# A change to a kernel

A Trainium2 kernel in raw Bass. Each change is traced through the code before it is run; then its result is given, and at the end why.

## The inputs

From the reference program:

~~~python
D_MODEL = 1024
BATCH = 1
SEQ = 512
DEPTH = 2
DEC_BATCH = 8
DEC_SEQ = 16
PAST_LEN = 512
CHUNK = 64
WINDOW = 128
N_WIN_CHUNKS = WINDOW // CHUNK
HEAD_DIM = 64
HEADS_A = 8
KV_HEADS_A = 2
GROUP = HEADS_A // KV_HEADS_A
SWA_SCALE = HEAD_DIM ** -0.5
HEADS_B = 8
Q_LORA = 384
KV_LORA = 128
NOPE_DIM = 64
ROPE_DIM = 32
V_DIM = 64
MLA_SCALE = (NOPE_DIM + ROPE_DIM) ** -0.5
ROPE_THETA = 10000.0
Q_BLOCK = 128
IN_SPLITS = (HEADS_A * HEAD_DIM, KV_HEADS_A * HEAD_DIM, KV_HEADS_A * HEAD_DIM, Q_LORA, KV_LORA, ROPE_DIM)
IN_W = sum(IN_SPLITS)
NUM_BUCKETS = 32
MAX_DIST = 128
D_FF = 2816
CONV_W = 3
ALPHA = (2 * DEPTH) ** 0.25
BETA = (8 * DEPTH) ** -0.25
LN_EPS = 1e-5
RMS_EPS = 1e-6
kernel_name = 'hybrid_swa_mla_convglu_stream_step'
f32 = jnp.float32
_drawn_inputs = setup_inputs
def setup_inputs(seed: int = 0) -> dict:
    key = jax.random.key(seed)
    ks = iter(jax.random.split(key, 32))
    def nrm(shape, scale):
        return jax.random.normal(next(ks), shape, f32) * scale
    L = DEPTH
    return {
        'x_prompt': nrm((BATCH, SEQ, D_MODEL), 1.0),
        'x_sample': nrm((DEC_BATCH, DEC_SEQ, D_MODEL), 1.0),
        'cache_swa_k': nrm((L, DEC_BATCH, WINDOW, KV_HEADS_A, HEAD_DIM), 1.0),
        'cache_swa_v': nrm((L, DEC_BATCH, WINDOW, KV_HEADS_A, HEAD_DIM), 1.0),
        'cache_mla_ckv': nrm((L, DEC_BATCH, PAST_LEN, KV_LORA), 1.0),
        'cache_mla_krope': nrm((L, DEC_BATCH, PAST_LEN, ROPE_DIM), 1.0),
        'state_conv': nrm((L, DEC_BATCH, CONV_W - 1, D_FF), 1.0),
        'rel_bias': nrm((NUM_BUCKETS, HEADS_A), 0.5),
        'w_in': nrm((L, D_MODEL, IN_W), D_MODEL ** -0.5),
        'attn_sinks': nrm((L, HEADS_A), 1.0),
        'q_norm': 1.0 + nrm((L, Q_LORA), 0.02),
        'w_uq': nrm((L, Q_LORA, HEADS_B, NOPE_DIM + ROPE_DIM), Q_LORA ** -0.5),
        'kv_norm': 1.0 + nrm((L, KV_LORA), 0.02),
        'w_uk': nrm((L, KV_LORA, HEADS_B, NOPE_DIM), KV_LORA ** -0.5),
        'w_uv': nrm((L, KV_LORA, HEADS_B, V_DIM), KV_LORA ** -0.5),
        'w_proj_a': nrm((L, HEADS_A * HEAD_DIM, D_MODEL), (HEADS_A * HEAD_DIM) ** -0.5),
        'w_proj_b': nrm((L, HEADS_B * V_DIM, D_MODEL), (HEADS_B * V_DIM) ** -0.5),
        'w_gate': nrm((L, D_MODEL, 2 * D_MODEL), D_MODEL ** -0.5),
        'b_gate': nrm((L, 2 * D_MODEL), 0.02),
        'w_out': nrm((L, D_MODEL, D_MODEL), D_MODEL ** -0.5 * BETA),
        'ln1_g': 1.0 + nrm((L, D_MODEL), 0.02),
        'ln1_b': nrm((L, D_MODEL), 0.02),
        'w_up': nrm((L, D_MODEL, 2 * D_FF), D_MODEL ** -0.5),
        'conv_w': nrm((L, CONV_W, D_FF), CONV_W ** -0.5),
        'conv_b': nrm((L, D_FF), 0.02),
        'w_down': nrm((L, D_FF, D_MODEL), D_FF ** -0.5 * BETA),
        'ln2_g': 1.0 + nrm((L, D_MODEL), 0.02),
        'ln2_b': nrm((L, D_MODEL), 0.02),
    }
def setup_inputs(seed=0):
    import zlib
    import numpy as np
    out = dict(_drawn_inputs(seed))
    spreads = {}
    factors = {'cache_mla_ckv': 2.826,
     'cache_mla_krope': 5.388,
     'rel_bias': 3.221,
     'attn_sinks': 8.0,
     'q_norm': 8.0,
     'kv_norm': 2.977,
     'b_gate': 8.0,
     'conv_b': 8.0}
    for name, (base, spread) in spreads.items():
        noise = np.random.default_rng([zlib.crc32(name.encode()), seed]).standard_normal(out[name].shape)
        drawn = base * np.exp(spread * noise) if base else spread * noise
        out[name] = __import__('jax').numpy.asarray(drawn.astype(out[name].dtype))
    for name, factor in factors.items():
        out[name] = (out[name] * factor).astype(out[name].dtype)
    return out
~~~

## The kernel

This version passes the check below. Parts that the changes do not touch are left out, as marked.

~~~python
from contextlib import ExitStack
import numpy as np
import concourse.bass as bass
from concourse import mybir
F32 = mybir.dt.float32
F32R = mybir.dt.float32r
ALU = mybir.AluOpType
ACT = mybir.ActivationFunctionType
AX = mybir.AxisListType.X
P = 128
DEPTH, D, SEQ, NREQ, TDEC, PAST, CHUNK, WINDOW = 2, 1024, 512, 8, 16, 512, 64, 128
TS = NREQ * TDEC
T = SEQ + TS
HT = T // 2
KD = D // P
HEADS, GROUPS, HD = 8, 2, 64
GH = HEADS // GROUPS
QL, KVL, ROPE, NOPE, VD = 384, 128, 32, 64, 64
KQ = QL // P
DFF, CW = 2816, 3
NF = DFF // P
F1, F2 = 12, 10
BUCKETS = 32
ALPHA = (2 * DEPTH) ** 0.25
SWA_SCALE = HD ** -0.5
MLA_SCALE = (NOPE + ROPE) ** -0.5
LN_EPS, RMS_EPS = 1e-5, 1e-6
NEG = -(2.0 ** 100)
NB = SEQ // P
WB = WINDOW + P
SKEYS = WINDOW + TDEC
BKEYS = PAST + TDEC
REL = 2 * P + WINDOW
PITCH = HEADS * REL
Z_W = [2048, 2048, 1024, 2048, 2048, 2048]
UQ_W = [1536, 1536]
SLAB_W = (Z_W + UQ_W + [2048] * KD + [2048] * 4 + [2048] * 4 + [2048] * F1 + [F1 * P] * KD + [2048] * F2 + [F2 * P] * KD)
NS = len(SLAB_W)
S_UQ = len(Z_W)
S_GATE = S_UQ + len(UQ_W)
S_PROJ = S_GATE + KD
S_OUT = S_PROJ + 4
# ... lines 43 to 47 left out
H_GP = S_GATE
NS_HOST = NS + 4
J_CQ, J_CKV, J_KR, J_QA0, J_SCQ, J_SCKV, J_QA2, J_KA, J_VA = 0, 3, 4, 5, 7, 8, 9, 11, 12
J_WUK, J_KN, J_NOPE, J_ROPE, J_LAT, J_V, J_TOK = 13, 14, 18, 22, 26, 27, 31
J_UV = 34
J_PROJ = J_UV + 1
J_OUT = J_PROJ + 2 * KD
# ... lines 55 to 58 left out
NJ = J_DN2 + KD + 3
JC = 3
def before_norm(job0, k):
    return job0 + k + (k >= 2)
J_SHIFT, J_SUM, J_SQUARES = 2, KD + 1, KD + 2
USERS = ([(0, 1), (2, 3), (4, 4), (5, 6), (9, 10), (11, 12), (J_NOPE + 3,) * 2, (J_ROPE + 3,) * 2]
# ... lines 65 to 68 left out
def half_slab(s, half):
    w = SLAB_W[s % NS]
    return slice(w // 2, w) if half else slice(0, w // 2)
V_CW, V_CB, V_BG = 0, CW * NF, (CW + 1) * NF
V_G1 = V_BG + 2 * KD
V_B1, V_G2, V_B2 = V_G1 + KD, V_G1 + 2 * KD, V_G1 + 3 * KD
V_QN = V_G1 + 4 * KD
V_KVN = V_QN + KQ
NV = V_KVN + 1
UNITS = [("Ap", i, g) for i in range(NB) for g in range(GH // 2)] + [("As", r, 0) for r in range(NREQ)]
# ... lines 79 to 83 left out
NU = len(UNITS)
BS_UNIT = [u for u, x in enumerate(UNITS) if x[0] == "Bs"]
AS_LAST = max(u for u, x in enumerate(UNITS) if x[0] == "As")
NG = 4 * KD
assert 2 * NG == 4 + 3 * NU // 2
def halves_behind(u, step):
    n = 3 * u + step
    return [] if n % 2 else [4 + n // 2]
def gate_ends(g):
    return divmod(4 * g - 6, 3)
def quarter_at_scores(u):
    return 0 if u < 2 else 2 * (4 + (3 * (u - 2) + 2) // 2)
def build(nc, inp, out):
    ctx = ExitStack()
    with ctx:
        def sb(name, shape, dt=F32):
            return ctx.enter_context(nc.sbuf_tensor(name, shape, dt))
# ... lines 101 to 123 left out
        def place(name, at, shape, dt=F32):
            size = int(np.prod(shape[1:]))
            used[0] = max(used[0], at + size)
            with ExitStack() as s:
                if at:
                    s.enter_context(nc.sbuf_tensor("below_" + name, [P, at], F32))
                return s.enter_context(nc.sbuf_tensor(name, shape, dt))
# ... lines 131 to 138 left out
        KB = NOPE + ROPE + NB
# ... lines 140 to 198 left out
        EXT = 2 + SEQ + NREQ * (TDEC + 2)
        NC_ = EXT - 2
# ... lines 201 to 209 left out
        ctx.enter_context(nc.sbuf_tensor("arena", [P, used[0]], F32))
        ps = ctx.enter_context(nc.psum_tensor("ps", [P, 8, 512], F32))
        def sem(name):
            return ctx.enter_context(nc.semaphore(name))
        raw_loaded = [sem("raw_loaded0"), sem("raw_loaded1")]
        raw_free, whi_ready, wlo_ready = sem("raw_free"), sem("whi_ready"), sem("wlo_ready")
        job_done, job_taken = sem("job_done"), sem("job_taken")
# ... lines 217 to 241 left out
        def by_half(name):
            return [sem(name + "0"), sem(name + "1")]
# ... lines 244 to 256 left out
        N_STORE = 7
        KF = KD - 2
        N_PAR = 11
        N_ROWS = 11
        gate_dram = nc.dram_tensor("gate_logits", (2 * KD, P, T), F32).ap()
        mask_dram = nc.dram_tensor("mask_rows", (2, NB, SEQ), F32).ap()
        table_dram = nc.dram_tensor("bias_table", (P * (PITCH + 1),), F32).ap()
        def cols(a):
            return slice(a * HT, (a + 1) * HT)
        def halves(ap):
            return ap.rearrange("p (a n) -> p a n", a=2)
        def pair(n, parts=slice(0, P)):
            k = 2 * (n % 4)
            return ps[parts, k:k + 2, 0:HT]
        def one(n, a):
            return ps[:, 2 * (n % 4) + a, 0:HT]
        def flat(bank, n, parts=slice(0, P)):
            return ps[parts, bank:bank + 2, :].rearrange("p a n -> p (a n)")[:, 0:n]
        def settle(eng):
            eng.sem_inc(settled, 1)
# ... lines 277 to 293 left out
        def row(t, j):
            if isinstance(j, int):
                return t[:, j, :]
            return t[:, bass.ds(j, 1), :].rearrange("p a n -> p (a n)")
        def row4(t, j):
            if isinstance(j, int):
                return t[:, j]
            return t[:, bass.ds(j, 1)].rearrange("p a r n -> p (a r) n")
        block = ctx.enter_context(nc.Block())
        @block.sync
        def _(sp):
# ... lines 305 to 323 left out
            with sp.Fori(0, DEPTH) as layer:
                def load_slab(s, slab=None, first=None):
                    sp.wait_ge(raw_free, layer * NS + (s if slab is None else slab) + 1)
                    settle(sp)
                    w = SLAB_W[s % NS]
                    at_ = (s if slab is None else slab) + (4 if s >= S_OUT else 0)
                    sp.dma_start(w_raw[:, s % 2, 0:w],
                                 inp["slabs"][bass.ds(layer * NS_HOST + at_, 1), :, 0:w]
                                 .rearrange("a p n -> p (a n)")).then_inc(raw_loaded[s % 2], 16)
                def load_gate(j):
                    sp.wait_ge(raw_free, layer * NS + S_GATE + j + 1)
                    settle(sp)
                    sp.dma_start(w_raw[:, j % 2, :].rearrange("p (a n) -> p a n", a=2),
                                 inp["slabs"][bass.ds(layer * NS_HOST + H_GP + 2 * j, 2), :, 0:KD * P]
                                 .rearrange("a p n -> p a n")).then_inc(raw_loaded[j % 2], 16)
                def load_proj(k):
                    sp.wait_ge(raw_free, layer * NS + S_PROJ + k + 1)
                    settle(sp)
                    sp.dma_start(w_raw[:, k % 2, :].rearrange("p (a n) -> p a n", a=4),
                                 inp["slabs"][bass.ds(layer * NS_HOST + H_GP + 4 * k, 4), :, KD * P:KD * P + 4 * P]
                                 .rearrange("a p n -> p a n")).then_inc(raw_loaded[k % 2], 16)
                def store_gate(g):
                    a = g % 2
                    sp.wait_ge(gate_taken, layer * NG + g + 2)
                    settle(sp)
                    sp.dma_start(gate_dram[g // 2, :, a * HT:(a + 1) * HT], logits[:, a, :]).then_inc(gate_stored[a], 16)
                def load_logits(j):
                    if j >= 3:
                        sp.wait_ge(mixed, layer * KD + j - 2)
                        settle(sp)
                    sp.dma_start(gates[:, j % 3, :, :], gate_dram[2 * j:2 * j + 2].rearrange("a p n -> p a n")
                                 ).then_inc(gate_loaded[j % 3], 16)
                def load_loop(s0, n, per):
                    settle(sp)
                    with sp.Fori(0, n) as i:
                        for k in range(per):
                            load_slab(s0 + k, s0 + k + i * per)
# ... lines 361 to 407 left out
                for k in range(2):
                    sp.wait_ge(qr_ready, layer * 2 + k + 1)
                    settle(sp)
                    for q in range(4):
                        sp.dma_start(qb[NOPE:NOPE + ROPE, 4 * k + q, :], q_r[32 * q:32 * q + 32, k, 0:SEQ]
                                     ).then_inc(rows_loaded, 16)
                sp.wait_ge(job_taken, layer * NJ + J_ROPE + 3 + 2)
                settle(sp)
                sp.dma_start(kc_t[:], at("kc_t").rearrange("a p r n -> p (a r) n")).then_inc(par_loaded, 16)
# ... lines 417 to 428 left out
                def load_cache(r):
                    sp.wait_ge(scores_done, layer * NU + (AS_LAST if r == 0 else BS_UNIT[r - 1]) + 1)
                    settle(sp)
                    if r >= 1:
                        sp.wait_ge(out_done, layer * NU + (AS_LAST if r == 1 else BS_UNIT[r - 2]) + 1)
                        settle(sp)
                    row = lambda name: inp[name][bass.ds(layer * NREQ + r, 1)].rearrange("a p n -> p (a n)")
                    sp.dma_start(ckvc[:, r % 2, :], row("ckvc")).then_inc(bs_loaded, 16)
                    sp.dma_start(ckvc_t[:], row("ckvc_t")).then_inc(bs_loaded, 16)
                    sp.dma_start(krc_t[ROPE:2 * ROPE, :], row("krc_t")).then_inc(bs_loaded, 16)
# ... lines 439 to 484 left out
            def low(s, slab, layer=0):
                for half in range(2):
                    c = half_slab(s, half)
                    pool.wait_ge(whi_ready, layer * (2 * NS) + slab * 2 + (half + 1))
                    pool.tensor_tensor(w_lo[:, s % 2, c], w_raw[:, s % 2, c],
                                       w_hi[:, s % 2, c].bitcast(F32), ALU.subtract).then_inc(wlo_ready, 1)
                pool.wait_ge(wlo_ready, layer * (2 * NS) + slab * 2 + 2)
                pool.sem_inc(raw_free, 1)
# ... lines 493 to 495 left out
                def low_loop(s0, n):
                    with pool.Fori(0, n) as i:
                        for k in range(2):
                            low(s0 + k, s0 + k + i * 2, layer)
                def add_up(which, k):
                    base = (layer * 2 + which)
                    pool.wait_ge(shifted, base * KF + k + 1)
                    if k >= 2:
                        pool.wait_ge(added_d, base * (KF - 1) + k - 1)
                    pool.tensor_tensor(sum_d[:], res[:, 0, :] if k == 1 else sum_d[:], res[:, k, :], ALU.add
                                       ).then_inc(added_d, 1)
                    pool.wait_ge(sq_made, base * KF + k + 1)
                    if k >= 2:
                        pool.wait_ge(added_sq, base * (KF - 1) + k - 1)
                    pool.tensor_tensor(sum_sq[:], sq[:, 0, :] if k == 1 else sum_sq[:], sq[:, k % 2, :], ALU.add
                                       ).then_inc(added_sq, 1)
                def add_half(which, a):
                    base = (layer * 2 + which)
                    pool.wait_ge(shifted_h[a], base * 2 + 1)
                    pool.wait_ge(added_d, base * (KF - 1) + KF - 1)
                    pool.tensor_tensor(sum_d[:, cols(a)], sum_d[:, cols(a)], res[:, KF, cols(a)], ALU.add
                                       ).then_inc(added_d_h[a], 1)
                    pool.wait_ge(sq_made_h[a], base * 2 + 1)
                    pool.wait_ge(added_sq, base * (KF - 1) + KF - 1)
                    pool.tensor_tensor(sum_sq[:, cols(a)], sum_sq[:, cols(a)], sq[:, 0, cols(a)], ALU.add
                                       ).then_inc(added_sq_h[a], 1)
# ... lines 522 to 548 left out
        def _(act):
            A = act.activation
# ... lines 551 to 561 left out
            with act.Fori(0, DEPTH) as layer:
                def high(s, i=0, per=0, jper=0, halves_=(0, 1)):
                    slab = s + i * per
                    for half in halves_:
                        act.wait_ge(raw_loaded[s % 2], layer * (NS * 8) + 8 * (slab - s % 2) + 16)
                        if S_GATE <= s - 2 < S_PROJ:
                            act.wait_ge(gate_done, layer * NG + 4 * (s - 2 - S_GATE) + 2 * half + 2)
                        else:
                            act.wait_ge(job_done, layer * NJ + (JC + USERS[s - 2][half] + 1) + i * jper)
                        c = half_slab(s, half)
                        A(w_hi[:, s % 2, c], w_raw[:, s % 2, c], ACT.Copy).then_inc(whi_ready, 1)
                def job(n):
                    act.wait_ge(job_done, layer * NJ + JC + n + 1)
                def taken(n):
                    act.wait_ge(job_taken, layer * NJ + n + 2)
                for k in range(KQ + 1):
                    taken(J_CQ + k)
# ... lines 579 to 626 left out
                def turned_half(u):
                    kind, i, g = UNITS[u]
                    b = u % 2
                    act.wait_ge(turned, layer * NU + u + 1)
                    if u >= 2:
                        act.wait_ge(out_done, layer * NU + u - 1)
                    A(*turned_copy(u, 0), ACT.Copy).then_inc(turned_act, 1)
                def take_gate(g):
                    m = g // 2
                    if m >= 1:
                        act.wait_ge(gate_stored[g % 2], layer * (8 * NG) + 16 * m)
                    act.wait_ge(gate_done, layer * NG + g + 1)
                    A(logits[:, g % 2, :], ps[:, 7, 0:HT], ACT.Identity,
                      bias=vec[:, V_BG + m % 2 * KD + m // 2:V_BG + m % 2 * KD + m // 2 + 1]).then_inc(gate_taken, 1)
                    if g % 2 == 1:
                        high(S_GATE + 2 + m // 2, halves_=(m % 2,))
# ... lines 643 to 661 left out
                for k in range(4):
                    act.wait_ge(job_taken, layer * NJ + J_UV + 2)
                    A(yb_hi[:, k, :], y_b[:, k, :], ACT.Copy).then_inc(yb_hi_ready, 1)
                def sigmoids(j):
                    act.wait_ge(gate_loaded[j % 3], layer * (16 * ((KD - j % 3 + 2) // 3)) + 16 * (j // 3 + 1))
                    for k in range(2):
                        A(gates[:, j % 3, k, :], gates[:, j % 3, k, :], ACT.Sigmoid).then_inc(gates_ready, 1)
# ... lines 669 to 676 left out
                def shift(job0):
                    act.wait_ge(job_done, layer * NJ + JC + job0 + J_SHIFT + 1)
                    A(halves(mean[:]), pair(job0 + J_SHIFT), ACT.Copy, scale=-1.0 / P).then_inc(shift_ready, 1)
                def square(which, k):
                    base = layer * 2 + which
                    act.wait_ge(shifted, base * KF + k + 1)
                    if k >= 2:
                        act.wait_ge(added_sq, base * (KF - 1) + max(k - 2, 1))
                    A(sq[:, k % 2, :], res[:, k, :], ACT.Square).then_inc(sq_made, 1)
                def square_half(which, a, k):
                    base = layer * 2 + which
                    act.wait_ge(shifted_h[a], base * 2 + k - KF + 1)
                    act.wait_ge(added_sq, base * (KF - 1) + k - 2)
                    A(sq[:, k % 2, cols(a)], res[:, k, cols(a)], ACT.Square).then_inc(sq_made_h[a], 1)
                def moments(which, job0, a):
                    base = layer * 2 + which
                    act.wait_ge(shifted_h[a], base * 2 + 2)
                    if a == 0:
                        act.wait_ge(first_half_done, base * 4 + 3)
                    else:
                        act.wait_ge(job_done, layer * NJ + JC + job0 + J_SUM + 1)
                    act.wait_ge(added_sq_h[a], base + 1)
                    A(sq[:, 0, cols(a)], one(job0 + J_SUM, a), ACT.Square, scale=1.0 / D).then_inc(mean_sq[a], 1)
                    A(mean[:, cols(a)], one(job0 + J_SUM, a), ACT.Copy, scale=-1.0 / D).then_inc(mean_ready[a], 1)
                def root(which, a):
                    act.wait_ge(var_ready[a], layer * 2 + which + 1)
                    A(std[:, cols(a)], std[:, cols(a)], ACT.Sqrt, bias=LN_EPS).then_inc(ln_std[a], 1)
                def norm(which, job0, v_beta, ahead0, ahead1):
                    base = layer * 2 + which
                    def tile(a, k):
                        act.wait_ge(ln_scaled[a], base * KD + k + 1)
                        A(x_hi[:, k, cols(a)], res[:, k, cols(a)], ACT.Identity, bias=vec[:, v_beta + k:v_beta + k + 1]
                          ).then_inc(xn_hi[a], 1)
                    def output(a, k):
                        act.wait_ge(xn_lo[a], layer * (2 * KD) + 2 * KD + k + 1)
                        A(res[:, k, cols(a)], res[:, k, cols(a)], ACT.Identity, bias=vec[:, v_beta + k:v_beta + k + 1]
                          ).then_inc(y_ready, 1)
# ... lines 714 to 745 left out
                def feed(j, k, jj, job0, n_first, ahead):
                    act.wait_ge(job_done, layer * NJ + JC + n_first + 2 * jj + 1)
                    act.wait_ge(conv_ready, layer * NF + j + 1)
                    ahead(k, (0,))
# ... lines 750 to 765 left out
                def feed_half(f0, nf, s0, job0, after):
                    with act.Fori(0, nf // 2 - 1) as i:
                        for k in range(2):
                            feed(i * 2 + (f0 + k), k, i * 2 + k, job0 + 2 * k, job0, lambda k, h: high(s0 + 2 + k, i, 2, 4, h))
                    for k in range(2):
                        feed(f0 + nf - 2 + k, k, nf - 2 + k, job0 + 2 * k, job0, lambda k, h: high(after + k, halves_=h))
                def down_half(s0, after):
                    with act.Fori(0, KD // 2 - 1) as i:
                        for k in range(2):
                            high(s0 + 2 + k, i, 2, 2)
                    high(after)
                    high(after + 1)
# ... lines 778 to 791 left out
        def _(dve):
            chained = [0]
            def link(ins):
                chained[0] += 1
                ins.then_inc(dve_chain, 1)
                dve.wait_ge(dve_chain, chained[0])
            def restart():
                dve.sem_clear(dve_chain)
                chained[0] = 0
            TT, TSC, STT = dve.tensor_tensor, dve.tensor_scalar, dve.scalar_tensor_tensor
# ... lines 802 to 813 left out
            with dve.Fori(0, DEPTH) as layer:
                restart()
                def job(n):
                    dve.wait_ge(job_done, layer * NJ + JC + n + 1)
                def take(n, to, src=None):
                    job(n)
                    dve.tensor_copy(to, pair(n) if src is None else src).then_inc(job_taken, 1)
# ... lines 821 to 823 left out
                dve.wait_ge(par_loaded, layer * (16 * N_PAR) + 16 * (N_PAR - 2))
                dve.wait_ge(y_ready, layer * (2 * KD) + 1)
                job(J_KR)
                link(TT(halves(kr_t[:, 0, :]), pair(J_KR, slice(0, 32)), halves(cos_t[0:32, :]), ALU.mult))
                TT(halves(kr_t[:, 1, :]), pair(J_KR, slice(32, 64)), halves(sin_t[32:64, :]), ALU.mult
                   ).then_inc(job_taken, 1)
                dve.wait_ge(job_taken, layer * NJ + J_KR + 2)
                TT(kr_r, kr_t[:, 0, :], kr_t[:, 1, :], ALU.add).then_inc(kr_ready, 1)
                TSC(nsink_p[:], sink_p[:], -1.0, None, ALU.mult).then_inc(sinks_ready, 1)
                TSC(nsink_s[:], sink_s[:], -1.0, None, ALU.mult).then_inc(sinks_ready, 1)
                def take_queries(n, to, streams):
                    job(n)
                    src = pair(n)
                    dve.tensor_copy(to[:, 0:HT], src[:, 0, :])
                    dve.tensor_copy(to[:, HT:SEQ], src[:, 1, 0:SEQ - HT])
                    src = src[:, 1, SEQ - HT:]
                    dve.tensor_copy(streams, src.rearrange("p (c r t) -> p c r t", c=streams.shape[1], t=TDEC)
                                    ).then_inc(job_taken, 1)
                def streams_a(t):
                    return q_a[:, :, SEQ:].rearrange("p c (r t n) -> p c r t n", r=2, t=GH)[:, :, :, t, :]
                for t in range(2):
                    take_queries(J_QA0 + t, q_a[:, t, :], streams_a(t))
                for k, n in enumerate((J_SCQ, J_SCKV)):
                    dve.wait_ge(rms_std, layer * 2 + k + 1)
                    link(dve.reciprocal(rms[:, k, :], rms[:, k, :]))
                    dve.sem_inc(job_taken, 1)
                for k in range(KQ):
                    STT(cqz[:, k, :], cqz[:, k, :], vec[:, V_QN + k:V_QN + k + 1], rms[:, 0, :], ALU.mult, ALU.mult
                        ).then_inc(cq_scaled, 1)
                STT(ckv_t[:], ckv_t[:], vec[:, V_KVN:V_KVN + 1], rms[:, 1, :], ALU.mult, ALU.mult
                    ).then_inc(ckv_ready, 1)
                for k in range(KQ):
                    dve.wait_ge(cq_hi_ready, layer * KQ + k + 1)
                    TT(cq_lo[:, k, :], cqz[:, k, :], cq_hi[:, k, :].bitcast(F32), ALU.subtract).then_inc(cq_lo_ready, 1)
                dve.wait_ge(cq_lo_ready, layer * KQ + KQ)
                for t in range(2):
                    take_queries(J_QA2 + t, q_a[:, 2 + t, :], streams_a(2 + t))
                take(J_KA, halves(k_t[:]))
                take(J_VA, halves(v_t[:]))
                take(J_WUK, w_uk[:].rearrange("p a n -> p (a n)"), ps[:, 2 * (J_WUK % 4), :])
                for k in range(4):
                    job(J_KN + k)
                    dve.tensor_copy(kb[0:NOPE, 2 * k + 1, :], ps[NOPE:P, 2 * ((J_KN + k) % 4), :]).then_inc(kn_odd, 1)
                    dve.wait_ge(kn_even, layer * 4 + k + 1)
                    dve.wait_ge(kn_odd, layer * 4 + k + 1)
                    dve.sem_inc(job_taken, 1)
                for k in range(4):
                    job(J_NOPE + k)
                    src = pair(J_NOPE + k)
                    for hh in range(2):
                        hp = slice(hh * NOPE, (hh + 1) * NOPE)
                        dve.tensor_copy(qb[0:NOPE, 2 * k + hh, 0:HT], src[hp, 0, :])
                        dve.tensor_copy(qb[0:NOPE, 2 * k + hh, HT:SEQ], src[hp, 1, 0:SEQ - HT])
                    dve.tensor_copy(q_nope[:, k, :], src[:, 1, SEQ - HT:]).then_inc(job_taken, 1)
                for k in range(2):
                    job(J_ROPE + 2 * k)
                    TT(halves(cqz[:, 0, :]), pair(J_ROPE + 2 * k), halves(cos_t[:]), ALU.mult).then_inc(job_taken, 1)
                    job(J_ROPE + 2 * k + 1)
                    TT(halves(cqz[:, 1, :]), pair(J_ROPE + 2 * k + 1), halves(sin_t[:]), ALU.mult).then_inc(job_taken, 1)
                    dve.wait_ge(job_taken, layer * NJ + J_ROPE + 2 * k + 3)
                    link(TT(q_r[:, k, :], cqz[:, 0, :], cqz[:, 1, :], ALU.add))
                    for q in range(4):
                        ins = dve.tensor_copy(q_rs[:, :, 4 * k + q, :],
                                              q_r[32 * q:32 * q + 32, k, SEQ:].rearrange("p (r n) -> p r n", r=NREQ))
                    ins.then_inc(qr_ready, 1)
                job(J_LAT)
                for hh in range(2):
                    ins = dve.tensor_copy(q_lat[:].rearrange("p r (k two n) -> p k two r n", two=2, n=TDEC)[:, :, hh],
                                          ps[:, 2 * (J_LAT % 4) + hh, :].rearrange("p (k r n) -> p k r n", k=4, r=NREQ))
                ins.then_inc(job_taken, 1)
                for k in range(NB):
                    dve.wait_ge(v_b_ready, layer * NB + k + 1)
                    dve.sem_inc(job_taken, 1)
                take(J_TOK, v_tok[:].rearrange("p a n -> p (a n)"), ps[:, 2 * (J_TOK % 4), :])
                take(J_TOK + 1, v_new.rearrange("p a n -> p (a n)"), flat(2 * ((J_TOK + 1) % 4), 1024, slice(0, TDEC)))
                take(J_TOK + 2, ckv_new.rearrange("p a n -> p (a n)"), flat(2 * ((J_TOK + 2) % 4), 1024, slice(0, TDEC)))
                def peaks(u):
                    kind, i, g = UNITS[u]
                    b = u % 2
                    dve.wait_ge(scores_done, layer * NU + u + 1)
                    if kind[0] == "A" and u >= 2:
                        dve.wait_ge(turned, layer * NU + u - 1)
                    if kind == "Ap":
                        n = P if i == 0 else WB
                        heads = lambda x: x.rearrange("p (g t) -> p g t", g=GROUPS)[:, :, 2 * g:2 * g + 2]
                        two = lambda x: x.rearrange("p (g t) -> p g t", g=GROUPS)
                        pr = probs[:, b, :].rearrange("p (a n) -> p a n", a=GH)[:, :, 0:n]
                        sc = flat(2 * b, 1024).rearrange("p (a n) -> p a n", a=GH)[:, :, 0:n]
                        bias = bias_p[:, GH * g:GH * (g + 1), WB - n:]
                        link(STT(pr, sc, SWA_SCALE, bias, ALU.mult, ALU.add))
                        link(dve.tensor_reduce(two(st_mx[:, b, :]), pr, AX, ALU.max))
                        link(STT(two(st_nm[:, b, :]), two(st_mx[:, b, :]), -1.0, heads(nsink_p[:]), ALU.mult, ALU.min))
                        TT(two(st_d[:, b, :]), two(st_nm[:, b, :]), heads(sink_p[:]), ALU.add).then_inc(peak_ready, 1)
                    elif kind == "As":
                        pr = probs[:, b, 0:SKEYS]
                        link(STT(pr, ps[:, 2 * b, 0:SKEYS], SWA_SCALE, bias_s[:], ALU.mult, ALU.add))
                        link(dve.tensor_reduce(st_mx[:, b, 0:1], pr, AX, ALU.max))
                        link(STT(st_nm[:, b, 0:1], st_mx[:, b, 0:1], -1.0, nsink_s[:], ALU.mult, ALU.min))
                        TT(st_d[:, b, 0:1], st_nm[:, b, 0:1], sink_s[:], ALU.add).then_inc(peak_ready, 1)
                    else:
                        if kind == "Bp":
                            m = 2
                            link(dve.tensor_reduce(st_mx[:, b, 0:2], ps[:, 2 * b:2 * b + 2, 0:(i + 1) * P], AX, ALU.max))
                        else:
                            m = 1
                            link(dve.tensor_reduce(st_mx[:, b, 0:1], flat(2 * b, BKEYS), AX, ALU.max))
                        TSC(st_nm[:, b, 0:m], st_mx[:, b, 0:m], -MLA_SCALE, None, ALU.mult).then_inc(peak_ready, 1)
                def normalise(u):
                    kind, i, g = UNITS[u]
                    b = u % 2
                    dve.wait_ge(exp_ready, layer * NU + u + 1)
                    m = {"Ap": GH, "Bp": 2}.get(kind, 1)
                    if kind[0] == "A":
                        link(TT(st_sum[:, b, 0:m], st_sum[:, b, 0:m], st_es[:, b, 0:m], ALU.add))
                    link(dve.reciprocal(st_ri[:, b, 0:m], st_sum[:, b, 0:m]))
                    n = {"Ap": P if i == 0 else WB, "As": SKEYS, "Bp": (i + 1) * P, "Bs": BKEYS}[kind]
                    for t in range(m):
                        pr = probs[:, b, t * (1024 // m):t * (1024 // m) + n]
                        ins = TSC(pr, pr, st_ri[:, b, t:t + 1], None, ALU.mult)
                    ins.then_inc(probs_ready, 1)
                def turned_half(u):
                    dve.wait_ge(turned, layer * NU + u + 1)
                    if u >= 2:
                        dve.wait_ge(out_done, layer * NU + u - 1)
                    dve.tensor_copy(*turned_copy(u, 1)).then_inc(turned_dve, 1)
                def take_out(u):
                    kind, i, g = UNITS[u]
                    o = ps[:, 6, :]
                    dve.wait_ge(out_done, layer * NU + u + 1)
                    if kind == "Ap":
                        to, src = y_a[:, 2 * g:2 * g + 2, i * P:(i + 1) * P], o[:, 0:2 * P].rearrange("p (t q) -> p t q", t=2)
                    elif kind == "As":
                        s0 = SEQ + i * TDEC
                        to, src = y_a[:, :, s0:s0 + TDEC], o[:, 0:GH * TDEC].rearrange("p (t q) -> p t q", t=GH)
                    elif kind == "Bp":
                        to, src = y_b[:, g, i * P:(i + 1) * P], o[:, 0:P]
                    else:
                        to, src = q_lat[:, i, :], o[:, 0:P]
                    dve.tensor_copy(to, src).then_inc(out_taken, 1)
                dve.wait_ge(bias_loaded, (layer + 1) * (16 * (HEADS + 2)))
                dve.memset(bias_p[0:CHUNK, :, WB - CHUNK:], NEG).then_inc(bias_masked, 1)
# ... lines 965 to 985 left out
                for j in range(KD):
                    for k, to in ((0, mix_a), (1, mix_b)):
                        dve.wait_ge(gates_ready, layer * (2 * KD) + 2 * j + k + 1)
                        job(J_PROJ + 2 * j + k)
                        TT(halves(to[:]), pair(J_PROJ + 2 * j + k), halves(gates[:, j % 3, k, :]), ALU.mult
                           ).then_inc(job_taken, 1)
                    dve.wait_ge(job_taken, layer * NJ + J_PROJ + 2 * j + 3)
                    TT(mix_a[:], mix_a[:], mix_b[:], ALU.add).then_inc(mixed, 1)
                    dve.wait_ge(h_hi_ready, layer * KD + j + 1)
                    TT(h_lo[:, j, :], mix_a[:], h_hi[:, j, :].bitcast(F32), ALU.subtract).then_inc(h_lo_ready, 1)
                    dve.wait_ge(h_lo_ready, layer * KD + j + 1)
                def residual(n, k, j, n_loop):
                    dve.wait_ge(job_done, layer * NJ + JC + n_loop + j + 1)
                    r = row(res, j)
                    STT(halves(r), halves(row(x_hi, j).bitcast(F32)), ALPHA, pair(n + k), ALU.mult, ALU.add
                        ).then_inc(job_taken, 1)
                    dve.wait_ge(job_taken, layer * NJ + n_loop + j + 2)
                    STT(r, row(x_lo, j).bitcast(F32), ALPHA, r, ALU.mult, ALU.add).then_inc(res_ready, 1)
                def take_shift(which, job0):
                    base = layer * 2 + which
                    dve.wait_ge(job_taken, layer * NJ + job0 + J_SHIFT + 1)
                    dve.wait_ge(shift_ready, base + 1)
                    dve.sem_inc(job_taken, 1)
                    for k in range(2):
                        TT(res[:, k, :], res[:, k, :], mean[:], ALU.add).then_inc(shifted, 1)
                def last_sum(which, n, k):
                    job(n)
                    TT(halves(res[:, k, :]), pair(n), halves(res[:, k, :]), ALU.add).then_inc(shifted, 1)
                    dve.wait_ge(shifted, (layer * 2 + which) * KF + k + 1)
                    dve.sem_inc(job_taken, 1)
                def last_sum_half(which, n, a, k):
                    base = layer * 2 + which
                    if a == 0:
                        dve.wait_ge(first_half_done, base * 4 + k - KF + 1)
                    else:
                        job(n)
                    TT(res[:, k, cols(a)], one(n, a), res[:, k, cols(a)], ALU.add).then_inc(shifted_h[a], 1)
                    if a == 1:
                        dve.wait_ge(shifted_h[1], base * 2 + k - KF + 1)
                        dve.sem_inc(job_taken, 1)
# ... lines 1026 to 1042 left out
                    def inverse(a):
                        dve.wait_ge(ln_std[a], base + 1)
                        link(dve.reciprocal(std[:, cols(a)], std[:, cols(a)]))
                    def centre(a, k):
                        TT(res[:, k, cols(a)], res[:, k, cols(a)], mean[:, cols(a)], ALU.add).then_inc(centred[a], 1)
                    def tile(a, k):
                        dve.wait_ge(centred[a], base * KD + k + 1)
                        STT(res[:, k, cols(a)], res[:, k, cols(a)], vec[:, v_gain + k:v_gain + k + 1], std[:, cols(a)],
                            ALU.mult, ALU.mult).then_inc(ln_scaled[a], 1)
                        if k + 2 < KD:
                            centre(a, k + 2)
                    def low(a, k):
                        dve.wait_ge(xn_hi[a], base * KD + (KD + k + 1))
                        STT(x_lo[:, k, cols(a)], res[:, k, cols(a)], vec[:, v_beta + k:v_beta + k + 1],
                            x_hi[:, k, cols(a)].bitcast(F32), ALU.add, ALU.subtract).then_inc(xn_lo[a], 1)
# ... lines 1058 to 1074 left out
                for k in range(KD):
                    n = before_norm(J_OUT, k)
                    if k < 2:
                        job(n)
                        STT(halves(res[:, k, :]), halves(x_hi[:, k, :].bitcast(F32)), ALPHA, pair(n), ALU.mult, ALU.add
                            ).then_inc(job_taken, 1)
                        dve.wait_ge(job_taken, layer * NJ + n + 2)
                        ins = STT(res[:, k, :], x_lo[:, k, :].bitcast(F32), ALPHA, res[:, k, :], ALU.mult, ALU.add)
                        if k == 0:
# ... lines 1084 to 1095 left out
                def feed(j, jj, job0, n_first):
# ... lines 1097 to 1101 left out
                    STT(f_conv[:, 0:NC_], f_ext[:, 0:EXT - 2], w(0), f_conv[:, 0:NC_], ALU.mult, ALU.add
                        ).then_inc(conv_ready, 1)
                    dve.wait_ge(job_done, layer * NJ + JC + n_first + 2 * jj + 2)
                    dve.wait_ge(gelu_ready, layer * NF + j + 1)
                    up = pair(job0 + 1)
# ... lines 1107 to 1116 left out
                def feed_half(f0, nf, job0):
                    settle(dve)
                    with dve.Fori(0, nf // 2) as i:
                        restart()
                        for k in range(2):
                            feed(i * 2 + (f0 + k), i * 2 + k, job0 + 2 * k, job0)
# ... lines 1123 to 1154 left out
        def _(pe):
            MM = pe.matmul
# ... lines 1157 to 1160 left out
            with pe.Fori(0, DEPTH) as layer:
                def start_job(n, i=0, per=0):
                    if n >= 4:
                        pe.wait_ge(job_taken, layer * NJ + (n - 3 + 1) + i * per)
                    else:
                        pe.wait_ge(job_taken, layer * NJ + 1)
                def weights(s, half, i=0, sper=0):
                    pe.wait_ge(whi_ready, layer * (2 * NS) + (2 * s + half + 1) + i * (2 * sper))
                    pe.wait_ge(wlo_ready, layer * (2 * NS) + (2 * s + half + 1) + i * (2 * sper))
# ... lines 1170 to 1178 left out
                            ready(t)
                        c = (tile0 + t) * P
                        wh, wl = w_hi[:, s % 2, c:c + P], w_lo[:, s % 2, c:c + P]
                        for x, w in ((hi, wh), (lo, wh), (hi, wl)):
                            for a in range(2):
                                ins = MM(out_[:, a, :], w, x[:, t, a * HT:(a + 1) * HT],
                                         start=t == 0 and w is wh and x is hi, stop=t == tiles - 1 and w is wl)
                    ins.then_inc(job_done, 1)
                def full(n, lhs, rhs, first=True, last=True, out_=None):
                    out_ = pair(n) if out_ is None else out_
                    for a in range(2):
                        ins = MM(out_[:, a, :], lhs, rhs[:, a * HT:(a + 1) * HT], start=first, stop=last)
                    return ins
                def four(n, s, before):
                    for a in range(2):
                        if a == 1:
                            for k in range(4):
                                start_job(n + k)
                        for t, slot in [(0, 0)] + [(t + 1 - slot, slot) for t in range(KD - 1) for slot in (0, 1)] + [(KD - 1, 1)]:
                            pe.wait_ge(xn_lo[a], before + t + 1)
                            for j in (2 * slot, 2 * slot + 1):
                                if t == 0 and a == 0:
                                    weights(s + slot, j % 2)
                                c = (j % 2 * KD + t) * P
                                wh, wl = w_hi[:, slot, c:c + P], w_lo[:, slot, c:c + P]
                                for x, w in ((x_hi, wh), (x_lo, wh), (x_hi, wl)):
                                    ins = MM(one(n + j, a), w, x[:, t, cols(a)],
                                             start=t == 0 and w is wh and x is x_hi, stop=t == KD - 1 and w is wl)
                                if t == KD - 1 and a == 1:
                                    ins.then_inc(job_done, 1)
                def z(n, s, tile0, part):
                    dense(n, s, tile0, KD, x_hi, x_lo, part)
                four(0, 0, layer * (2 * KD))
                z(4, 2, 0, 2)
                z(5, 3, 0, 0)
                z(6, 3, KD, 1)
                for n, tiles in ((J_SCQ, range(KQ)), (J_SCKV, [KQ])):
                    start_job(n)
                    pe.wait_ge(consts_loaded, 32)
                    pe.wait_ge(sq_ready, layer * (KQ + 1) + tiles[-1] + 1)
                    for k in tiles:
                        ins = full(n, ones[:], cq_sq[:, k, :], k == tiles[0], k == tiles[-1])
                    ins.then_inc(job_done, 1)
                z(9, 4, 0, 0)
                z(10, 4, KD, 1)
                z(11, 5, 0, 0)
                z(12, 5, KD, 1)
                start_job(J_WUK)
                pe.wait_ge(par_loaded, layer * (16 * N_PAR) + 16 * (N_PAR - 2))
                for k in range(4):
                    ins = pe.transpose(ps[:, 2 * (J_WUK % 4), k * P:(k + 1) * P], ukc[:, k, :], ident[:])
                ins.then_inc(job_done, 1)
                pe.wait_ge(ckv_ready, layer + 1)
                pe.wait_ge(job_taken, layer * NJ + J_WUK + 2)
                for k in range(4):
                    start_job(J_KN + k)
                    MM(ps[:, 2 * ((J_KN + k) % 4), :], w_uk[:, k, :], ckv_t[:, 0:SEQ], start=True, stop=True
                       ).then_inc(job_done, 1)
                pe.wait_ge(cq_lo_ready, layer * KQ + KQ)
                for k in range(4):
                    dense(J_NOPE + k, S_UQ, KQ * k, KQ, cq_hi, cq_lo, {0: 0, 2: 1}.get(k))
                for k in range(4):
                    dense(J_ROPE + k, S_UQ + 1, KQ * k, KQ, cq_hi, cq_lo, {0: 0, 2: 1}.get(k))
                start_job(J_LAT)
                for k in range(4):
                    for hh in range(2):
                        hp = slice(hh * NOPE, (hh + 1) * NOPE)
                        ins = MM(ps[:, 2 * (J_LAT % 4) + hh, k * TS:(k + 1) * TS], ukc[hp, k, :], q_nope[hp, k, :],
                                 start=True, stop=True)
                ins.then_inc(job_done, 1)
                pe.wait_ge(job_taken, layer * NJ + J_LAT + 2)
                for b in range(NB):
                    start_job(J_V + b)
                    MM(ps[:, 2 * ((J_V + b) % 4), :], ckv_t[:, b * P:(b + 1) * P], uv[:], start=True, stop=True
                       ).then_inc(job_done, 1)
                start_job(J_TOK)
                for b in range(NB):
                    ins = pe.transpose(ps[:, 2 * (J_TOK % 4), b * P:(b + 1) * P], v_t[:, b * P:(b + 1) * P], ident[:])
                ins.then_inc(job_done, 1)
                for k, src in ((1, v_t), (2, ckv_t)):
                    start_job(J_TOK + k)
                    bank = 2 * ((J_TOK + k) % 4)
                    for r in range(NREQ):
                        c = SEQ + r * TDEC
                        ins = pe.transpose(ps[0:TDEC, bank + r // 4, (r % 4) * P:(r % 4 + 1) * P],
                                           src[:, c:c + TDEC], ident[:])
                    ins.then_inc(job_done, 1)
                def scores(u):
                    kind, i, g = UNITS[u]
                    b = u % 2
                    bank = 2 * b
                    if u >= 2:
                        pe.wait_ge(probs_ready, layer * NU + u - 1)
                    if kind == "Ap":
                        n = P if i == 0 else WB
                        k0 = (i + 1) * P - n
                        for t in range(2):
                            for gg in range(GROUPS):
                                gp = slice(gg * HD, (gg + 1) * HD)
                                ins = MM(ps[:, bank + gg, t * WB:t * WB + n], q_a[gp, 2 * g + t, i * P:(i + 1) * P],
                                         k_t[gp, k0:k0 + n], start=True, stop=True)
                    elif kind == "As":
                        if i == 0:
                            pe.wait_ge(par_loaded, layer * (16 * N_PAR) + 16 * N_PAR)
                        settle(pe)
                        s0 = SEQ + i * TDEC
                        for gg in range(GROUPS):
                            gp = slice(gg * HD, (gg + 1) * HD)
                            lhs = q_a[gp, i // 2, SEQ + (i % 2) * GH * TDEC:SEQ + (i % 2 + 1) * GH * TDEC]
                            MM(ps[gp, bank, 0:WINDOW], lhs, kc_t[gp, i, :], start=True, stop=True)
                            ins = MM(ps[gp, bank, WINDOW:SKEYS], lhs, k_t[gp, s0:s0 + TDEC], start=True, stop=True)
                    elif kind == "Bp":
                        n = (i + 1) * P
                        for k in range(2):
                            h = 2 * g + k
                            ins = MM(ps[:, bank + k, 0:n], qb[0:KB, h, i * P:(i + 1) * P], kb[0:KB, h, 0:n],
                                     start=True, stop=True)
                    else:
                        s0 = SEQ + i * TDEC
                        pe.wait_ge(bs_loaded, layer * (48 * NREQ) + 48 * (i + 1))
                        old, new = ps[:, bank, 0:PAST], ps[:, bank + 1, 0:TDEC]
                        rot = q_rs[:, i, :, :].rearrange("p h n -> p (h n)")
                        MM(old, q_lat[:, i, :], ckvc_t[:], start=True, stop=False)
                        MM(new, q_lat[:, i, :], ckv_t[:, s0:s0 + TDEC], start=True, stop=False)
                        MM(old, rot, krc_t[ROPE:2 * ROPE, :], start=False, stop=True)
                        ins = MM(new, rot, kr_r[:, s0:s0 + TDEC], start=False, stop=True)
                    ins.then_inc(scores_done, 1)
                def turn(u):
                    kind, i, g = UNITS[u]
                    b = u % 2
                    pe.wait_ge(probs_ready, layer * NU + u + 1)
                    if u >= 1:
                        pe.wait_ge(turned_act, layer * NU + u)
                        pe.wait_ge(turned_dve, layer * NU + u)
                    pr = probs[:, b, :]
                    def tr(half, c, src, n=P):
                        return pe.transpose(ps[0:n, 4 + half, c:c + P], src, ident[:])
                    if kind == "Ap":
                        for t in range(GH):
                            for k in range(1 if i == 0 else 2):
                                ins = tr(t // 2, (t % 2) * WB + k * P, pr[:, t * WB + k * P:t * WB + (k + 1) * P])
# ... lines 1320 to 1331 left out
                def values(u):
# ... lines 1333 to 1366 left out
                    ins.then_inc(out_done, 1)
                pe.wait_ge(job_taken, layer * NJ + J_UV + 1)
                pe.wait_ge(kr_ready, layer + 1)
                pe.wait_ge(qr_ready, layer * 2 + 2)
# ... lines 1371 to 1416 left out
                def sums(which, job0, k):
                    base = layer * 2 + which
                    if k == 1:
                        start_job(job0 + J_SHIFT)
                        pe.wait_ge(first_ready, base + 1)
                        full(job0 + J_SHIFT, ones[:], res[:, 0, :]).then_inc(job_done, 1)
                def half_sums(which, job0, a):
                    base = layer * 2 + which
                    for n, added, rest, made, last in (
                            (job0 + J_SUM, added_d_h[a], sum_d, shifted_h[a], res[:, KD - 1, cols(a)]),
                            (job0 + J_SQUARES, added_sq_h[a], sum_sq, sq_made_h[a], sq[:, 1, cols(a)])):
                        if a == 0:
                            start_job(n)
                        pe.wait_ge(added, base + 1)
                        MM(one(n, a), ones[:], rest[:, cols(a)], start=True, stop=False)
                        pe.wait_ge(made, base * 2 + 2)
                        MM(one(n, a), ones[:], last, start=False, stop=True).then_inc((first_half_done, job_done)[a], 1)
# ... lines 1434 to 1455 left out
                def up_half(s0, job0, n):
                    settle(pe)
                    with pe.Fori(0, n) as i:
                        for k in range(2):
                            g = dict(i=i, jper=4, sper=2)
                            dense(job0 + 2 * k, s0 + k, 0, KD, x_hi, x_lo, 0, **g)
                            dense(job0 + 2 * k + 1, s0 + k, KD, KD, x_hi, x_lo, 1, **g)
                def rows(t, f0):
                    pe.wait_ge(fh_lo_ready, layer * NF + (f0 + t + 1))
                def down_half(s0, job0, nf):
                    settle(pe)
                    with pe.Fori(0, 2) as i:
                        for k in range(4):
                            dense(job0 + k, s0 + k, 0, nf, hf_hi, hf_lo, 2, i=i, jper=4, sper=4,
                                  ready=(lambda t: rows(t, 0)) if k == 0 else None)
# ... lines 1471 to 1479 left out
def tiles_of(w, cols):
    w = w[:, cols]
    return w.reshape(w.shape[0] // P, P, w.shape[1]).transpose(1, 0, 2).reshape(P, -1)
# ... lines 1483 to 1494 left out
    def slab(*parts):
        x = np.concatenate(parts, 1)
        out.append(np.concatenate([x, np.zeros((P, 2048 - x.shape[1]), x.dtype)], 1))
# ... lines 1498 to 1516 left out
def rows_of(v):
    return v.reshape(-1, P).T
def constants():
    f = np.float32
    pos = np.concatenate([np.arange(SEQ), np.tile(PAST + np.arange(TDEC), NREQ)]).astype(f)
# ... lines 1522 to 1536 left out
    return {
        "cos": np.tile(np.concatenate([cos, cos]), (4, 1)), "sin": np.tile(np.concatenate([-sin, sin]), (4, 1)),
        "hot": hot, "mask_q": mask_q, "ident": np.eye(P, dtype=f), "ones": np.ones((P, P), f),
    }
OUTS = {
# ... lines 1542 to 1545 left out
def kernel(x_prompt, x_sample, cache_swa_k, cache_swa_v, cache_mla_ckv, cache_mla_krope, state_conv,
# ... lines 1547 to 1551 left out
    L = range(DEPTH)
# ... lines 1553 to 1578 left out
    inp = {k[3:]: nc.dram_tensor(k, v.shape, mybir.dt.from_np(v.dtype), kind="ExternalInput").ap()
           for k, v in arrays.items()}
    out = {k: nc.dram_tensor("out_" + k, v, F32, kind="ExternalOutput").ap() for k, v in OUTS.items()}
# ... lines 1582 to 1589 left out
    def window(keep, new):
        new = new[:, WINDOW:].reshape(DEPTH, NREQ, TDEC, P)
        return np.concatenate([keep, new], 2).reshape(DEPTH, NREQ, WINDOW, GROUPS, HD)
# ... lines 1593 to 1598 left out
~~~

## The check

Each version is built for the chip and then run in the instruction-level simulator with its race detector on. The run must end, and the outputs must be finite and agree with the reference within bounds. A version can fail by a data race, a semaphore race, a deadlock, NaN or inf, wrong values, a read of memory that it has not written, or a refusal by the build. The simulator fills memory that was never written with NaN and refuses most reads of bytes that still belong to an earlier tile.

## Change 1, to the kernel above

~~~diff
--- before.py
+++ after.py
@@ -1246,7 +1246,6 @@
                         ins = MM(ps[:, 2 * (J_LAT % 4) + hh, k * TS:(k + 1) * TS], ukc[hp, k, :], q_nope[hp, k, :],
                                  start=True, stop=True)
                 ins.then_inc(job_done, 1)
-                pe.wait_ge(job_taken, layer * NJ + J_LAT + 2)
                 for b in range(NB):
                     start_job(J_V + b)
                     MM(ps[:, 2 * ((J_V + b) % 4), :], ckv_t[:, b * P:(b + 1) * P], uv[:], start=True, stop=True
~~~

### Trace

1. There is one hunk, in the PE program between the J_LAT job and the J_V loop. It deletes `pe.wait_ge(job_taken, layer * NJ + J_LAT + 2)`. It touches the semaphore `job_taken` as PE sees it, and the timing of four matmuls that read `ckv_t` and `uv` and write PSUM banks `2 * ((J_V + b) % 4)`. No buffer, shape, index or increment changes.

2. Numbers: J_LAT = 26, J_V = 27 to 30, J_TOK = 31. `taken(n)` waits for n + 2, so the removed wait asked for 28 in layer 0, meaning job 26 had been taken by DVE. What remains is `start_job(J_V + b)`, with target n - 2: 25, 26, 27, 28. The first three jobs can now start with job 26 still held by DVE; the fourth asks for 28, the removed value.

3. Can a J_V matmul overwrite PSUM that is still being read? J_LAT writes `ps[:, 2 * (J_LAT % 4) + hh, ...]`, banks 4 and 5.
   - b = 0 writes bank 6, last used by job 23, and 25 means job 23 is taken.
   - b = 1 writes bank 0, used by job 24; 26 covers it.
   - b = 2 writes bank 2, used by job 25; 27 covers it.
   - b = 3 writes bank 4, which DVE reads for J_LAT; 28 covers it, because the second J_LAT copy carries `ins.then_inc(job_taken, 1)`.

   In layer 1 every target rises by NJ alike. The Trainium skill's PSUM page makes the collision unit a bank by quadrant, and the early matmuls are in other banks than 4 and 5. No conflict arises.

4. Does that last increment also cover the first J_LAT copy, from bank 4? Both copies are on DVE, whose queue is strict FIFO. The later one increments on completion. The removed wait relied on the same increment, so its target in `start_job(30)` is equally strong.

5. Are the operands ready without the wait? `ckv_t` is awaited by `pe.wait_ge(ckv_ready, layer + 1)` before J_KN, and no printed line rewrites it before J_V. `q_lat`, which J_LAT's take produces, is not an operand of J_V.

6. Who writes `uv`? Its load is in lines left out. PE waited `par_loaded` for 16 * (N_PAR - 2) at J_WUK. DVE asks only for that same count before J_KR, and its J_LAT copies carry no further load wait. The deleted wait therefore added no printed wait on a parameter load. Whether `uv` is in those nine loads cannot be read off, but the deletion does not alter it.

7. Can the semaphores be confused? All printed `job_taken` increments in the job sequence are on DVE, in program order. Each J_V job is credited by `dve.wait_ge(v_b_ready, layer * NB + k + 1)` followed by `dve.sem_inc(job_taken, 1)`, after the J_LAT copies. An early ACT copy raises `v_b_ready`, but DVE credits it only in turn. `job_done` is raised by PE in order, so `job(J_LAT)` still means 26.

8. Could it deadlock? A deleted wait adds no dependency, and `start_job` for 31 asks for 29, job 27 taken, as before.

9. What runs earlier outside PE? ACT may fill `v_b` from bank 6 once job 27 is done, while DVE can still be at J_ROPE + 2, J_ROPE + 3, the `q_r` add from `cqz`, or the J_LAT copies. Would `v_b` share bytes with `cqz`, `q_r` or the rotary tables? `place` does permit overlays, but the placement of `v_b` and the ACT loop that fills it are left out. If they overlapped, the deleted wait could have been the ordering edge. No printed line shows such an overlap, so this stays open.

10. Do later PE readers need the lost edge? `scores` for "Bs" reads `q_lat`. Before the units PE waits `job_taken` for J_UV + 1 = 35, which exceeds what was removed, and `qr_ready` for 2. J_TOK's targets, 29 to 31, also exceed 28.

11. Weighing: PSUM reuse, operands, counts and later readers all close on printed lines. The riskiest access on PE is the b = 3 write to bank 4, closed by `start_job(J_V + 3)` asking for 28. The remaining risk is an unseen overlay of `v_b` on bytes DVE still uses, which would be a data race. On the printed lines the removed wait is redundant for PE, so a pass is forecast with that reservation.

Verdict before the run: it passes the check (chance of passing: 62 in 100).

### Result

The version failed with a semaphore race.

~~~text
SemaphoreRace: PE (I-6533) waits for semaphore $106 job_taken >= 28, which can be met by DVE (I-3764) (incremented it to 28) and also by DVE (I-3766) (incremented it to 29): on hardware the wait may pass after either.
~~~

## Trying a fix

PE's wait for 28 is `start_job(J_V + 3)`, target n - 2 with n = 30. DVE's increment to 28 rides on the second J_LAT copy's completion; its increment to 29 is the first `dve.sem_inc(job_taken, 1)` after `v_b_ready`, a sequencer instruction that does not await that copy. Before the change, job 27 started after 28, so 29 followed both through `v_b_ready`. Without the deleted wait, job 27 starts at 25, and its `v_b_ready` can release the `sem_inc` while the copy still runs. The count can then reach 28 without the copy, and job 30 can overwrite bank 4 too early. The repair must order DVE's credits after its own copy. One DVE wait does so and leaves jobs 27 to 29 free to start early.

~~~diff
--- before.py
+++ after.py
@@ -892,4 +892,5 @@
                                           ps[:, 2 * (J_LAT % 4) + hh, :].rearrange("p (k r n) -> p k r n", k=4, r=NREQ))
                 ins.then_inc(job_taken, 1)
+                dve.wait_ge(job_taken, layer * NJ + J_LAT + 2)
                 for k in range(NB):
                     dve.wait_ge(v_b_ready, layer * NB + k + 1)
~~~

With the wait, the increment to 29 follows the one to 28, so PE's wait for 28 again implies that the J_LAT copies are done. The awaited copy stands earlier on DVE and needs only job 26, so no cycle arises, and no count changes. The remaining risk is step 9's: `v_b` may overlay bytes that DVE still reads, in left-out lines, which the first message could have hidden. The printed lines show no such overlay, so a pass is likelier. Chance of passing: 80 in 100.

The patched version passed the check.

The pass confirms that ordering the credits behind DVE's own copy closes the reported race; the patched version was not run on a chip. The patch cures the fault: one wait makes the order real and keeps the deletion, so jobs 27 to 29 keep their early start. It gives up only early credits for the J_V jobs. The try's "must" is too strict: an increment to 29 that is ordered after PE's wait for 28 is safe too, as it was with the deleted wait, but restoring that wait would take back the change.

## Why change 1 failed

The rule comes from the Trainium skill's PSUM page: an engine instruction's increment fires at completion, while sequencer-only semaphore operations wait only until earlier instructions are dispatched. Before the change, the PE wait ahead of the J_V loop kept the credits behind the copies. The line that raises `v_b_ready` is left out; that it follows job 27 is inferred, and it agrees with the message.

A chip could be harmed (not run): job 30 may write bank 4 while the first J_LAT copy still reads it, a collision by the same page.

The trace in hindsight. Step 7 failed: "All printed `job_taken` increments in the job sequence are on DVE, in program order", and "DVE credits it only in turn". It assumed that issue order on one engine is increment order. `then_inc` on a copy and a bare `dve.sem_inc` differ, and the code shows it: `take_shift` waits on `job_taken` before its `sem_inc`, and the J_KN loop waits on `kn_odd`. The J_V loop had no such wait of its own.

The b = 3 case of step 3, its "No conflict arises" and the conclusion of step 4 fall with it; the targets 25 to 27 hold, since DVE itself waits for 27 before the J_LAT copies. "28 covers it" holds only if the copy made the 28, and the FIFO argument covers the two copies, not the `sem_inc`. So "equally strong" is false: the deleted wait came before job 27, the remaining one after it.

Step 10's "J_TOK's targets, 29 to 31, also exceed 28" likewise proves nothing about the copy; two early credits could reach 29. Its 35 does stand, since that needs every increment up to it. Step 11 repeats the fault: the bank 4 write is not "closed by `start_job(J_V + 3)` asking for 28", and "redundant for PE" is false.

Step 9's `v_b` overlay was not reported. The patched version still lets job 27 start at 25, and it passed.

To carry over. When a wait on a counting semaphore is removed, check whether it kept a later increment, such as a bare `sem_inc`, behind an earlier one that another wait counts. Program order alone does not put a bare `sem_inc` behind a completion increment on the same engine. Where all increments are of 1, as on `job_taken` here, a reached value tells which increments made it only where every other increment is ordered after the wait or after the increments that the wait counted.
